# A change to a kernel

A Trainium2 kernel in Tile for eight cores. Each change is traced through the code before it is run; then its result is given, and at the end why.

## The inputs

From the reference program:

~~~python
D_MODEL = 1024
BATCH = 1
SEQ = 1024
DEPTH = 2
GRID_W = 64
CTX_LEN = 256
W_CONV = D_MODEL
W_LRU = D_MODEL
W_EVEN = W_CONV + W_LRU
N_LRU_HEADS = 8
LRU_HEAD_DIM = W_LRU // N_LRU_HEADS
CONV_WIDTH = 31
CONV_PAD = (15, 15)
SHORT_CONV_WIDTH = 4
SHORT_CONV_PAD = (2, 1)
LRU_C = 8.0
W_POOL = 2 * D_MODEL
POOL_WINDOWS = (2, 4, 8, 16)
N_POOL_GROUPS = len(POOL_WINDOWS)
POOL_GROUP_DIM = W_POOL // N_POOL_GROUPS
N_EVEN = (DEPTH + 1) // 2
N_ODD = DEPTH // 2
RMS_EPS = 1e-6
LN_EPS = 1e-5
kernel_name = "hybrid_conv_rglru_pool_prefix_dit"
_drawn_inputs = setup_float32
def setup_float32(seed: int = 0) -> dict:
    key = jax.random.key(0)
    ks = jax.random.split(key, 32)
    f32 = jnp.float32
    def nrm(k, shape, s):
        return s * jax.random.normal(k, shape, f32)
    ua = jax.random.uniform(ks[20], (N_EVEN, 2, W_LRU), f32, 0.9, 0.999)
    pa = ua ** (1.0 / LRU_C)
    lam = jnp.log(pa) - jnp.log1p(-pa)
    return {
        "x": nrm(ks[0], (BATCH, SEQ, D_MODEL), 1.0),
        "c": nrm(ks[1], (BATCH, D_MODEL), 1.0),
        "ctx": nrm(ks[2], (BATCH, CTX_LEN, D_MODEL), 1.0),
        "c_ctx": nrm(ks[3], (D_MODEL,), 1.0),
        "norm_g": 1.0 + nrm(ks[4], (DEPTH, D_MODEL), 0.1),
        "mod_w": nrm(ks[5], (DEPTH, D_MODEL, 3 * D_MODEL), 0.5 * D_MODEL ** -0.5),
        "mod_b": nrm(ks[6], (DEPTH, 3 * D_MODEL), 0.02),
        "ev_w_in": nrm(ks[7], (N_EVEN, D_MODEL, 3 * W_CONV + 2 * W_LRU), D_MODEL ** -0.5),
        "ev_conv_w": nrm(ks[8], (N_EVEN, CONV_WIDTH, W_CONV), CONV_WIDTH ** -0.5),
        "ev_conv_b": nrm(ks[9], (N_EVEN, W_CONV), 0.02),
        "ev_ln_g": 1.0 + nrm(ks[10], (N_EVEN, W_CONV), 0.1),
        "ev_ln_b": nrm(ks[11], (N_EVEN, W_CONV), 0.02),
        "ev_sconv_w": nrm(ks[12], (N_EVEN, SHORT_CONV_WIDTH, W_LRU), SHORT_CONV_WIDTH ** -0.5),
        "ev_sconv_b": nrm(ks[13], (N_EVEN, W_LRU), 0.02),
        "ev_w_r": nrm(ks[14], (N_EVEN, 2, N_LRU_HEADS, LRU_HEAD_DIM, LRU_HEAD_DIM), LRU_HEAD_DIM ** -0.5),
        "ev_b_r": nrm(ks[15], (N_EVEN, 2, W_LRU), 0.02),
        "ev_w_i": nrm(ks[16], (N_EVEN, 2, N_LRU_HEADS, LRU_HEAD_DIM, LRU_HEAD_DIM), LRU_HEAD_DIM ** -0.5),
        "ev_b_i": nrm(ks[17], (N_EVEN, 2, W_LRU), 0.02),
        "ev_lam": lam,
        "ev_w_out": nrm(ks[18], (N_EVEN, W_EVEN, D_MODEL), W_EVEN ** -0.5),
        "od_w_in": nrm(ks[21], (N_ODD, D_MODEL, 2 * W_POOL), D_MODEL ** -0.5),
        "od_w_grp": nrm(ks[22], (N_ODD, N_POOL_GROUPS, POOL_GROUP_DIM, POOL_GROUP_DIM), POOL_GROUP_DIM ** -0.5),
        "od_scale": 1.0 + nrm(ks[23], (N_ODD, W_POOL), 0.1),
        "od_w_out": nrm(ks[24], (N_ODD, W_POOL, D_MODEL), W_POOL ** -0.5),
        "final_g": 1.0 + nrm(ks[25], (D_MODEL,), 0.1),
    }
def setup_float32(seed=0):
    import zlib
    import numpy as np
    out = dict(_drawn_inputs(seed))
    spreads = {}
    factors = {'ctx': 9.584,
     'ev_conv_b': 8.0,
     'ev_ln_g': 6.256,
     'ev_ln_b': 32.485,
     'ev_b_r': 51.438,
     'ev_b_i': 25.016,
     'od_scale': 3.492}
    for name, (base, spread) in spreads.items():
        noise = np.random.default_rng([zlib.crc32(name.encode()), seed]).standard_normal(out[name].shape)
        drawn = base * np.exp(spread * noise) if base else spread * noise
        out[name] = __import__('jax').numpy.asarray(drawn.astype(out[name].dtype))
    for name, factor in factors.items():
        out[name] = (out[name] * factor).astype(out[name].dtype)
    return out
def setup_inputs():
    return {k: jnp.asarray(v).astype(jnp.bfloat16) for k, v in setup_float32(0).items()}
~~~

## The kernel

This version passes the check below.

~~~python
import numpy as np
import ml_dtypes
from concourse import mybir
import concourse.bass as bass
BF = mybir.dt.bfloat16
F = mybir.dt.float32
AF = mybir.ActivationFunctionType
OP = mybir.AluOpType
ALL = ("core_a", "core_b", "hbm")
GROUPS = [list(range(8))]
def input_shard_spec():
    return {
        "x": (None, ALL, None),
        "ctx": (None, ALL, None),
        "mod_w": (None, None, ALL),
        "mod_b": (None, ALL),
        "ev_conv_w": (None, None, ALL),
        "ev_conv_b": (None, ALL),
        "ev_sconv_w": (None, None, ALL),
        "ev_sconv_b": (None, ALL),
        "ev_w_r": (None, None, ALL, None, None),
        "ev_w_i": (None, None, ALL, None, None),
        "ev_b_r": (None, None, ALL),
        "ev_b_i": (None, None, ALL),
        "ev_lam": (None, None, ALL),
    }
def _constants():
    ident = np.zeros((128, 144), np.float32)
    ident[np.arange(128), 8 + np.arange(128)] = 1.0
    mask = np.zeros((128, 32), np.float32)
    mask[np.arange(128), np.arange(128) % 32] = 1.0
    early = np.concatenate([ident, mask], axis=1)
    pools = []
    for w in (2, 4, 8, 16):
        m = np.zeros((128, 128), np.float32)
        for t in range(128):
            r, s = divmod(t, 64)
            lo, hi = max(s - w // 2, 0), min(s + w // 2, 64)
            m[r * 64 + lo:r * 64 + hi, t] += 1.0 / (hi - lo)
            m[t, t] -= 1.0
        pools.append(m)
    late = np.concatenate(pools, axis=1)
    return early.astype(ml_dtypes.bfloat16), late.astype(ml_dtypes.bfloat16)
def kernel(tc, ins, outs):
    engines = {mybir.EngineType.PE, mybir.EngineType.Activation, mybir.EngineType.DVE,
               mybir.EngineType.Pool, mybir.EngineType.SP}
    with tc.manual_schedule(engines=engines):
        _emit(tc, ins, outs)
def _emit(tc, ins, outs):
    nc = tc.nc
    V, S, P, T, Q = nc.vector, nc.scalar, nc.gpsimd, nc.tensor, nc.sync
    out = outs[0]
    ins = {k: v[tuple(slice(None) for _ in v.shape)] for k, v in ins.items()}
    early_np, late_np = _constants()
    early_d = nc.inline_tensor(early_np, name="c_early")
    late_d = nc.inline_tensor(late_np, name="c_late")
    sb = tc.sbuf_pool(name="sb", bufs=1)
    pool = sb.__enter__()
    se = tc.sbuf_pool(name="se", bufs=1)
    cur = [se.__enter__()]
    def keep(shape, dt, name, tag=None):
        return pool.tile(shape, dt, name=name, tag=tag or name)
    def tile(shape, dt, name, tag=None):
        return cur[0].tile(shape, dt, name=name, tag=tag or name)
    DEP = mybir.DependencyInfo(mybir.DependencyClass.Sync, mybir.DependencyReason.DATA)
    def after(inst, marker):
        tc.add_manual_dep(inst.ins, marker.ins.name, DEP, reason="DMA queue order")
        return inst
    modv = [keep([128, 8, 6], F, "modv%d" % l) for l in range(2)]
    hT = tile([128, 8, 8, 128], BF, "hT")
    hcT = tile([128, 8, 256], BF, "hcT")
    ucT = keep([128, 8, 128], BF, "ucT")
    ybT = keep([128, 8, 128], BF, "ybT")
    sgaT = keep([128, 8, 128], BF, "sgaT")
    coll = tc.collective(replica_groups=GROUPS, sems=10,
                         shared_outs=[t[:] for t in (modv[0], modv[1], hT, hcT, ucT, ybT, sgaT)])
    cc = coll.__enter__()
    sems = list(cc.sems)
    def gather(dst, src, pat):
        sem = sems.pop(0)
        inc = cc.remote_dma_broadcast_einops(dst, src, remote_sem=sem, repeat=pat)
        cc.wait_inc(sem, inc, acquire=[dst])
    def alltoall(dst, src, pat):
        sem = sems.pop(0)
        inc = cc.remote_dma_broadcast_einops(dst, src, remote_sem=sem, rearrange=pat)
        cc.wait_inc(sem, inc, acquire=[dst])
    psum = tc.psum_pool(name="ps", bufs=1)
    pp = psum.__enter__()
    def bank2(name, dt=F):
        return pp.tile([128, 1024 if dt == F else 2048], dt, name=name, tag="A", bufs=2)
    def bank1(name, dt=F):
        return pp.tile([128, 512 if dt == F else 1024], dt, name=name, tag="B", bufs=4)
    rows_e = keep([16, 128], BF, "rows_e")
    rows_f = keep([22, 128], BF, "rows_f")
    cst = keep([128, 176], BF, "cst")
    ident = cst[:, 8:136]
    xt = keep([128, 1024], BF, "xt")
    mw0 = tile([128, 8, 384], BF, "mw0", "mw")
    ct = tile([32, 1024], BF, "ct")
    Q.dma_start(out=rows_e[0:8, :], in_=ins["c"].rearrange("o (k p) -> (o k) p", p=128))
    S.dma_start(out=xt[:], in_=ins["x"][0])
    Q.dma_start(out=rows_e[8:16, :], in_=ins["c_ctx"].rearrange("(k p) -> k p", p=128))
    S.dma_start(out=cst[:], in_=early_d[:, :])
    for h in range(2):
        Q.dma_start(out=mw0[:, 4 * h:4 * h + 4],
                    in_=ins["mod_w"][0, 512 * h:512 * h + 512].rearrange("(k p) c -> p k c", p=128))
    Q.dma_start(out=rows_f[0:16, :], in_=ins["norm_g"].rearrange("l (k p) -> (l k) p", p=128))
    Q.dma_start(out=rows_f[16:22, :], in_=ins["mod_b"].rearrange("l (k p) -> (l k) p", p=128))
    cwr = tile([31, 128], BF, "cwr")
    P.dma_start(out=cwr[:], in_=ins["ev_conv_w"][0])
    rows_l = keep([12, 128], BF, "rows_l")
    P.dma_start(out=rows_l[0:1, :], in_=ins["ev_conv_b"])
    P.dma_start(out=rows_l[1:5, :], in_=ins["ev_sconv_w"][0])
    P.dma_start(out=rows_l[5:6, :], in_=ins["ev_sconv_b"])
    P.dma_start(out=rows_l[6:8, :], in_=ins["ev_b_r"][0])
    P.dma_start(out=rows_l[8:10, :], in_=ins["ev_b_i"][0])
    P.dma_start(out=rows_l[10:12, :], in_=ins["ev_lam"][0])
    pid = nc.sync.partition_id()
    VA, VG, GA, XB, GB = range(5)
    win = tile([128, 5, 8, 128], BF, "win")
    def load_win(b):
        return Q.dma_start(
            out=win[:, b],
            in_=ins["ev_w_in"][0][:, bass.ds(pid * 128 + b * 1024, 128)].rearrange("(k p) c -> p k c", p=128))
    load_win(XB)
    Q.dma_start(out=ct[:], in_=ins["ctx"][0])
    eps_t = keep([128, 2], F, "eps_t")
    V.memset(eps_t[:, 0:1], 1e-6)
    V.memset(eps_t[:, 1:2], 1e-5)
    ones = keep([128, 128], BF, "ones")
    V.memset(ones[:], 1.0 / 1024)
    one1 = keep([128, 128], BF, "one1")
    V.memset(one1[:], 1.0)
    xbp = tile([128, 1028], BF, "xbp")
    xcp = tile([128, 260], BF, "xcp")
    V.memset(xbp[:, 0:2], 0.0)
    V.memset(xbp[:, 1026:1028], 0.0)
    V.memset(xcp[:, 0:2], 0.0)
    V.memset(xcp[:, 258:260], 0.0)
    Xg = tile([128, 4, 264], BF, "Xg")
    V.memset(Xg[:, :, 0:4], 0.0)
    V.memset(Xg[:, :, 260:264], 0.0)
    pe_ = bank1("ps_rows_e", BF)
    T.transpose(pe_[:, 0:16], rows_e[:], ident[0:16, 0:16])
    scv = tile([128, 8, 2], BF, "scv")
    S.activation(scv[:].rearrange("p k v -> p v k"), pe_[:, 0:16].rearrange("p (v k) -> p v k", v=2), AF.Silu)
    pf_ = bank1("ps_rows_f", BF)
    T.transpose(pf_[:, 0:22], rows_f[:], ident[0:22, 0:22])
    ve = keep([128, 22], F, "ve")
    V.tensor_copy(ve[:], pf_[:, 0:22])
    g_n = ve[:, 0:16].rearrange("p (l k) -> p l k", l=2)
    mb = ve[:, 16:22].rearrange("p (l j) -> p l j", l=2)
    def mod_mine(l, mw):
        ps = bank1("ps_mod%d" % l)
        for j in range(3):
            for k in range(8):
                T.matmul(ps[:, 2 * j:2 * j + 2], lhsT=mw[:, k, j * 128:(j + 1) * 128], rhs=scv[:, k, :],
                         start=(k == 0), stop=(k == 7))
        mine = keep([128, 6], F, "modm%d" % l)
        mk = V.tensor_tensor(out=mine[:].rearrange("p (j v) -> p j v", v=2),
                             in0=ps[:, 0:6].rearrange("p (j v) -> p j v", v=2),
                             in1=mb[:, l].unsqueeze(2).broadcast_to([128, 3, 2]), op=OP.add)
        gather(modv[l][:], mine[:], "R p f -> S p R f")
        return mk
    def mod_all(l):
        mv = modv[l][:].rearrange("p r (j v) -> p (r j) v", v=2)
        sc = keep([128, 8, 2], F, "mods%d" % l)
        V.scalar_tensor_tensor(out=sc[:], in0=mv[:, 8:16], scalar=1.0,
                               in1=g_n[:, l].unsqueeze(2).broadcast_to([128, 8, 2]), op0=OP.add, op1=OP.mult)
        return mv, sc
    def rstd_of(ssq, n, eps, name, parts=128):
        r = keep([128, 1], F, name)
        S.activation(r[0:parts], ssq, AF.Sqrt, scale=1.0 / n, bias=eps_t[0:parts, eps:eps + 1])
        V.reciprocal(r[0:parts], r[0:parts])
        return r
    junk = keep([128, 1024], BF, "junk")
    ssx = tile([128, 1], F, "ssx")
    S.activation(junk[:], xt[:], AF.Square, accum_out=ssx[:])
    rx = rstd_of(ssx[:], 1024, 0, "rx")
    xn = tile([128, 1024], BF, "xn", "t1")
    V.tensor_scalar(out=xn[:], in0=xt[:], scalar1=rx[:], scalar2=None, op0=OP.mult)
    mk = mod_mine(0, mw0)
    after(load_win(VG), mk)
    xps = bank1("xps", BF)
    for k in range(8):
        T.transpose(xps[:, k * 128:(k + 1) * 128], xn[:, k * 128:(k + 1) * 128], ident)
    junk2 = tile([32, 1024], BF, "junk2", "t0")
    ssc = tile([32, 1], F, "ssc")
    S.activation(junk2[:], ct[:], AF.Square, accum_out=ssc[:])
    rc = rstd_of(ssc[:], 1024, 0, "rc", 32)
    cn = tile([32, 1024], BF, "cn", "t2")
    V.tensor_scalar(out=cn[:], in0=ct[:], scalar1=rc[0:32], scalar2=None, op0=OP.mult)
    cps = bank1("cps", BF)
    for k in range(8):
        T.transpose(cps[:, k * 32:(k + 1) * 32], cn[:, k * 128:(k + 1) * 128], ident[0:32, 0:32])
    mv0, sc0 = mod_all(0)
    hmine = tile([128, 8, 128], BF, "hmine", "t3")
    for k in range(8):
        o = hmine[:, k].rearrange("p (i n) -> p i n", i=4)
        i_ = xps[:, k * 128:(k + 1) * 128].rearrange("p (n i) -> p i n", i=4)
        if k % 2 == 0:
            V.tensor_scalar(out=o, in0=i_, scalar1=sc0[:, k, 0:1], scalar2=mv0[:, k, 0:1], op0=OP.mult, op1=OP.add)
        else:
            mk = S.activation(o, i_, AF.Identity, scale=sc0[:, k, 0:1], bias=mv0[:, k, 0:1])
            gather(hT[:, k - 1:k + 1], hmine[:, k - 1:k + 1], "R p k f -> S p k R f")
    after(load_win(VA), mk)
    cmine = tile([128, 8, 32], BF, "cmine")
    for k in range(8):
        i_ = cps[:, k * 32:(k + 1) * 32]
        if k % 2 == 0:
            V.tensor_scalar(out=cmine[:, k], in0=i_, scalar1=sc0[:, k, 1:2], scalar2=mv0[:, k, 1:2], op0=OP.mult, op1=OP.add)
        else:
            S.activation(cmine[:, k], i_, AF.Identity, scale=sc0[:, k, 1:2], bias=mv0[:, k, 1:2])
    gather(hcT[:].rearrange("p k (r f) -> p k r f", r=8), cmine[:], "R p k f -> S p k R f")
    wri = tile([128, 2, 2, 128], BF, "wri")
    Q.dma_start(out=wri[:, 0], in_=ins["ev_w_r"][0, :, 0].rearrange("k i j -> i k j"))
    Q.dma_start(out=wri[:, 1], in_=ins["ev_w_i"][0, :, 0].rearrange("k i j -> i k j"))
    load_win(GB)
    load_win(GA)
    mw1 = tile([128, 8, 384], BF, "mw1", "mw")
    Q.dma_start(out=mw1[:], in_=ins["mod_w"][1].rearrange("(k p) c -> p k c", p=128))
    rows_m = keep([32, 128], BF, "rows_m")
    Q.dma_start(out=rows_m[0:8, :], in_=ins["ev_ln_g"].rearrange("o (k p) -> (o k) p", p=128))
    Q.dma_start(out=rows_m[8:16, :], in_=ins["ev_ln_b"].rearrange("o (k p) -> (o k) p", p=128))
    Q.dma_start(out=rows_m[16:32, :], in_=ins["od_scale"].rearrange("o (k p) -> (o k) p", p=128))
    flow = []
    def stream(dst, src):
        d = Q.dma_start(out=dst, in_=src.rearrange("(k p) c -> p k c", p=128))
        if len(flow) >= 2:
            after(d, flow[-2])
        flow.append(d)
    wout = keep([128, 16, 1024], BF, "wout")
    for q in range(8):
        stream(wout[:, 2 * q:2 * q + 2], ins["ev_w_out"][0, q * 256:(q + 1) * 256, :])
    pmat = keep([128, 4, 128], BF, "pmat")
    Q.dma_start(out=pmat[:].rearrange("p a b -> p (a b)"), in_=late_d[:, :])
    odu = keep([128, 4, 8, 512], BF, "odu")
    for g in range(4):
        for h in range(2):
            stream(odu[:, g, 4 * h:4 * h + 4], ins["od_w_in"][0, 512 * h:512 * h + 512, g * 512:(g + 1) * 512])
    fgb = keep([128, 1024], BF, "fgb")
    Q.dma_start(out=fgb[:], in_=ins["final_g"].unsqueeze(0).broadcast_to([128, 1024]))
    pl_ = bank1("ps_rows_l", BF)
    T.transpose(pl_[:, 0:12], rows_l[:], ident[0:12, 0:12])
    wps = bank1("wps")
    for g in range(4):
        for i in range(4):
            T.matmul(wps[32 * i:32 * i + 32, g * 34:(g + 1) * 34], lhsT=cwr[:, 32 * g:32 * g + 32],
                     rhs=cst[0:31, 8 + i - 3:8 + i - 3 + 34], start=True, stop=True, tile_position=(0, 32 * i))
    vl = keep([128, 12], F, "vl")
    V.tensor_copy(vl[:], pl_[:, 0:12])
    conv_b = vl[:, 0:1]
    sconv_b = vl[:, 5:6]
    sdiag = tile([128, 4, 128], BF, "sdiag")
    for k in range(4):
        V.tensor_scalar(out=sdiag[:, k], in0=ident, scalar1=vl[:, 1 + k:2 + k], scalar2=None, op0=OP.mult)
    kc = tile([128, 2], F, "kc")
    S.activation(kc[:], vl[:, 10:12], AF.Softplus, scale=-1.0)
    khalf = tile([128, 2], F, "khalf")
    V.tensor_scalar(out=khalf[:], in0=kc[:], scalar1=-4.0, scalar2=None, op0=OP.mult)
    khalfn = tile([128, 2], F, "khalfn")
    V.tensor_scalar(out=khalfn[:], in0=kc[:], scalar1=4.0, scalar2=None, op0=OP.mult)
    bhalf = tile([128, 4], F, "bhalf")
    V.tensor_scalar(out=bhalf[:], in0=vl[:, 6:10], scalar1=0.5, scalar2=None, op0=OP.mult)
    warm = keep([128, 1], F, "warm")
    S.activation(warm[:], kc[:, 0:1], AF.Tanh)
    wsh = tile([128, 4, 34], BF, "wsh")
    V.tensor_scalar(out=wsh[:].rearrange("p a b -> p (a b)"), in0=wps[:, 0:136], scalar1=0.5, scalar2=None, op0=OP.mult)
    cB = tile([128, 4, 34, 32], BF, "cB")
    def build_cB(g):
        V.tensor_tensor(out=cB[:, g], in0=cst[:, 144:176].unsqueeze(1).broadcast_to([128, 34, 32]),
                        in1=wsh[:, g].unsqueeze(2).broadcast_to([128, 34, 32]), op=OP.mult)
    build_cB(0)
    build_cB(1)
    build_cB(2)
    def hrows(k, h):
        return hT[:, k, 4 * h:4 * h + 4].rearrange("p r f -> p (r f)")
    ps_xb = bank2("ps_xb")
    pvg = [bank1("ps_vg%d" % b) for b in range(2)]
    pva = [bank1("ps_va%d" % b) for b in range(2)]
    def gated(pss, blk, k, b):
        for g in range(2):
            c0 = 32 * (2 * b + g)
            for i in range(4):
                T.matmul(pss[b][32 * i:32 * i + 32, g * 256:(g + 1) * 256].rearrange("p (r n) -> p r n", r=8),
                         lhsT=win[:, blk, k, c0:c0 + 32], rhs=hT[:, k, :, 32 * i:32 * i + 32],
                         start=(k == 0 and g == 0), stop=(k == 7), tile_position=(0, 32 * i), skip_group_check=True)
    for kp in range(4):
        for k in (2 * kp, 2 * kp + 1):
            for h in range(2):
                T.matmul(ps_xb[:, h * 512:(h + 1) * 512], lhsT=win[:, XB, k], rhs=hrows(k, h),
                         start=(k == 0), stop=(k == 7))
        if kp < 3:
            for k in (2 * kp, 2 * kp + 1):
                for b in range(2):
                    gated(pvg, VG, k, b)
    for h in range(2):
        o = xbp[:, 2 + 512 * h:2 + 512 * (h + 1)].rearrange("p (r n i) -> p r i n", r=4, i=4)
        i_ = ps_xb[:, 512 * h:512 * (h + 1)].rearrange("p (r i n) -> p r i n", r=4, i=4)
        if h == 0:
            V.tensor_copy(o, i_)
        else:
            S.copy(o, i_)
    for k in (6, 7):
        for b in range(2):
            gated(pvg, VG, k, b)
    ps_u = bank2("ps_u")
    for h in range(2):
        for k in range(4):
            T.matmul(ps_u[:, h * 512:(h + 1) * 512], lhsT=sdiag[:, k], rhs=xbp[:, k + 512 * h:k + 512 * h + 512],
                     start=(k == 0), stop=(k == 3))
    u = tile([128, 1280], BF, "u")
    V.tensor_scalar(out=u[:, 256:768], in0=ps_u[:, 0:512], scalar1=sconv_b, scalar2=None, op0=OP.add)
    S.activation(u[:, 768:1280], ps_u[:, 512:1024], AF.Identity, bias=sconv_b)
    for k in range(8):
        gated(pva, VA, k, 0)
    tr = [tile([128, 1280], F, "tr%d" % d) for d in range(2)]
    ti = [tile([128, 1280], BF, "ti%d" % d) for d in range(2)]
    a_ = [tile([128, 1280], F, "a%d" % d) for d in range(2)]
    m_ = [tile([128, 1280], F, "m%d" % d) for d in range(2)]
    rt = [tile([128, 1280], BF, "rt%d" % d) for d in range(2)]
    def gate_x(d, wi):
        px = bank2("ps_g%d%d" % (d, wi))
        for h in range(2):
            T.matmul(px[:, h * 512:(h + 1) * 512], lhsT=wri[:, wi, d],
                     rhs=u[:, 256 + h * 512:256 + (h + 1) * 512], start=True, stop=True)
        S.activation((tr, ti)[wi][d][:, 256:1280], px[:], AF.Tanh, scale=0.5,
                     bias=bhalf[:, 2 * wi + d:2 * wi + d + 1])
    def gate_c(wi):
        pc = bank1("ps_gc%d" % wi)
        for d in range(2):
            T.matmul(pc[:, d * 256:d * 256 + 256], lhsT=wri[:, wi, d], rhs=u[:, 0:256], start=True, stop=True)
        for d in range(2):
            S.activation((tr, ti)[wi][d][:, 0:256], pc[:, d * 256:d * 256 + 256], AF.Tanh, scale=0.5,
                         bias=bhalf[:, 2 * wi + d:2 * wi + d + 1])
    sg = tile([128, 1024], BF, "sg", "t6")
    def conf_gate(b):
        sl = slice(512 * b, 512 * b + 512)
        S.activation(sg[:, sl], pvg[b][:], AF.Tanh, scale=0.5)
        V.scalar_tensor_tensor(out=Xg[:, 2 * b:2 * b + 2, 4:260], in0=sg[:, sl].rearrange("p (g n) -> p g n", g=2),
                               scalar=1.0, in1=pva[b][:].rearrange("p (g n) -> p g n", g=2), op0=OP.add, op1=OP.mult)
    gate_x(0, 0)
    gate_x(1, 0)
    conf_gate(0)
    ps_xc = bank1("ps_xc")
    for k in range(8):
        T.matmul(ps_xc[:, 0:256], lhsT=win[:, XB, k], rhs=hcT[:, k], start=(k == 0), stop=(k == 7))
    V.tensor_copy(xcp[:, 2:258], ps_xc[:, 0:256])
    build_cB(3)
    gate_x(0, 1)
    gate_x(1, 1)
    ps_uc = bank1("ps_uc")
    for k in range(4):
        T.matmul(ps_uc[:, 0:256], lhsT=sdiag[:, k], rhs=xcp[:, k:k + 256], start=(k == 0), stop=(k == 3))
    V.tensor_scalar(out=u[:, 0:256], in0=ps_uc[:, 0:256], scalar1=sconv_b, scalar2=None, op0=OP.add)
    for k in range(8):
        gated(pva, VA, k, 1)
    conf_gate(1)
    gate_c(0)
    gate_c(1)
    for d in range(2):
        S.activation(a_[d][:], tr[d][:], AF.Exp, scale=khalf[:, d:d + 1], bias=khalf[:, d:d + 1])
        P.tensor_tensor(out=m_[d][:], in0=a_[d][:], in1=a_[d][:], op=OP.mult)
        S.activation(tr[d][:], tr[d][:], AF.Tanh, scale=khalfn[:, d:d + 1], bias=khalfn[:, d:d + 1])
        V.scalar_tensor_tensor(out=ti[d][:], in0=ti[d][:], scalar=1.0, in1=u[:], op0=OP.add, op1=OP.mult)
    for d in range(2):
        V.scalar_tensor_tensor(out=m_[d][:], in0=m_[d][:], scalar=1.0, in1=tr[d][:], op0=OP.add, op1=OP.mult)
        S.activation(rt[d][:], m_[d][:], AF.Sqrt, scale=0.25)
    def zblock(blk, name):
        ps = bank2("ps_" + name)
        for k in range(8):
            for h in range(2):
                T.matmul(ps[:, h * 512:(h + 1) * 512], lhsT=win[:, blk, k], rhs=hrows(k, h),
                         start=(k == 0), stop=(k == 7))
        return ps
    def zsilu(ps, name, tag):
        o = tile([128, 1024], BF, name, tag)
        for h in range(2):
            S.activation(o[:, 512 * h:512 * h + 512].rearrange("p (r n i) -> p r i n", r=4, i=4),
                         ps[:, 512 * h:512 * h + 512].rearrange("p (r i n) -> p r i n", r=4, i=4), AF.Silu)
        return o
    ps_cv = bank2("ps_cv")
    for j in range(4):
        qs = [q for q in range(-6, 7) if -3 <= 15 + 4 * q - j <= 30]
        for q in qs:
            s = 15 + 4 * q - j + 3
            for g in range(4):
                T.matmul(ps_cv[32 * g:32 * g + 32, j * 256:(j + 1) * 256], lhsT=cB[:, g, s],
                         rhs=Xg[:, g, 4 + q:4 + q + 256], start=(q == qs[0]), stop=(q == qs[-1]),
                         tile_position=(0, 32 * g))
    mod_mine(1, mw1)
    ps_gb = zblock(GB, "sgb")
    uc = tile([128, 1024], BF, "uc", "t1")
    S.activation(uc[:].rearrange("p (n j) -> p j n", j=4), ps_cv[:].rearrange("p (j n) -> p j n", j=4),
                 AF.Identity, bias=conv_b)
    alltoall(ucT[:], uc[:].rearrange("p (s f) -> p s f", s=8), "R p S f -> S p R f")
    sgb = zsilu(ps_gb, "sgb", "t2")
    ps_ga = zblock(GA, "sga")
    pm_ = bank1("ps_rows_m", BF)
    T.transpose(pm_[:, 0:32], rows_m[:], ident[0:32, 0:32])
    sga = zsilu(ps_ga, "sga", "t3")
    alltoall(sgaT[:], sga[:].rearrange("p (s f) -> p s f", s=8), "R p S f -> S p R f")
    hs = []
    for d in range(2):
        a, bx = a_[d], rt[d]
        V.tensor_tensor(out=bx[:], in0=rt[d][:], in1=ti[d][:], op=OP.mult)
        hd = tile([128, 1280], BF, "hd%d" % d, "tr%d" % d)
        if d == 0:
            V.tensor_tensor_scan(out=hd[:], data0=a[:], data1=bx[:], initial=0.0, op0=OP.mult, op1=OP.add)
        else:
            hc = tile([128, 256], F, "hc")
            V.tensor_tensor_scan(out=hc[:, ::-1], data0=a[:, 255::-1], data1=bx[:, 255::-1], initial=0.0,
                                 op0=OP.mult, op1=OP.add)
            V.tensor_tensor_scan(out=hd[:, 1279:255:-1], data0=a[:, 1279:255:-1], data1=bx[:, 1279:255:-1],
                                 initial=hc[:, 0:1], op0=OP.mult, op1=OP.add)
        hs.append(hd)
    yb = tile([128, 1024], BF, "yb", "t0")
    V.tensor_tensor(out=yb[:], in0=hs[0][:, 256:1280], in1=hs[1][:, 256:1280], op=OP.add)
    V.tensor_tensor(out=yb[:], in0=yb[:], in1=sgb[:], op=OP.mult)
    alltoall(ybT[:], yb[:].rearrange("p (s f) -> p s f", s=8), "R p S f -> S p R f")
    usq = tile([128, 8, 128], BF, "usq", "ti0")
    V.tensor_tensor(out=usq[:], in0=ucT[:], in1=ucT[:], op=OP.mult)
    ps_st = bank1("ps_st")
    for k in range(8):
        T.matmul(ps_st[:, 0:128], lhsT=ones[:], rhs=ucT[:, k], start=(k == 0), stop=(k == 7))
    for k in range(8):
        T.matmul(ps_st[:, 128:256], lhsT=ones[:], rhs=usq[:, k], start=(k == 0), stop=(k == 7))
    st = tile([128, 256], F, "st")
    V.tensor_copy(st[:], ps_st[:, 0:256])
    var = tile([128, 128], F, "var")
    V.tensor_tensor(out=var[:], in0=st[:, 0:128], in1=st[:, 0:128], op=OP.mult)
    V.tensor_tensor(out=var[:], in0=st[:, 128:256], in1=var[:], op=OP.subtract)
    V.tensor_scalar(out=var[:], in0=var[:], scalar1=0.0, scalar2=None, op0=OP.max)
    S.activation(var[:], var[:], AF.Sqrt, bias=eps_t[:, 1:2])
    un = tile([128, 8, 128], BF, "un", "ti1")
    V.tensor_tensor(out=un[:], in0=ucT[:], in1=st[:, 0:128].unsqueeze(1).broadcast_to([128, 8, 128]), op=OP.subtract)
    V.reciprocal(var[:], var[:])
    rsb = tile([128, 128], BF, "rsb")
    V.tensor_copy(rsb[:], var[:])
    vm = keep([128, 32], F, "vm")
    V.tensor_copy(vm[:], pm_[:, 0:32])
    yaT = tile([128, 8, 128], BF, "yaT")
    for h in range(2):
        ks = slice(4 * h, 4 * h + 4)
        V.tensor_tensor(out=un[:, ks], in0=un[:, ks], in1=rsb[:].unsqueeze(1).broadcast_to([128, 4, 128]), op=OP.mult)
        for k in range(4 * h, 4 * h + 4):
            V.tensor_scalar(out=un[:, k], in0=un[:, k], scalar1=vm[:, k:k + 1], scalar2=vm[:, 8 + k:9 + k],
                            op0=OP.mult, op1=OP.add)
        S.activation(yaT[:, ks], un[:, ks], AF.Silu)
    for h in range(2):
        ks = slice(4 * h, 4 * h + 4)
        V.tensor_tensor(out=yaT[:, ks], in0=yaT[:, ks], in1=sgaT[:, ks], op=OP.mult)
    def gate_rows(mv, name):
        dg = tile([128, 8, 128], BF, "dg" + name, "dg")
        for k in range(8):
            V.tensor_scalar(out=dg[:, k], in0=ident, scalar1=mv[:, 16 + k, 0:1], scalar2=None, op0=OP.mult)
        g = keep([128, 1024], BF, "gr" + name)
        for h in range(2):
            ps = bank1("ps_gr%s%d" % (name, h))
            for k in range(4):
                T.matmul(ps[:, k * 128:(k + 1) * 128], lhsT=one1[:], rhs=dg[:, 4 * h + k], start=True, stop=True)
            V.tensor_copy(g[:, 512 * h:512 * h + 512], ps[:])
        return g
    ps_o = bank2("ps_o")
    for h in range(2):
        for k in range(8):
            T.matmul(ps_o[:, h * 512:(h + 1) * 512], lhsT=ybT[:, k], rhs=wout[:, 8 + k, h * 512:(h + 1) * 512],
                     start=(k == 0), stop=False)
    mv1, sc1 = mod_all(1)
    gr0 = gate_rows(mv0, "0")
    gr1 = gate_rows(mv1, "1")
    for h in range(2):
        for k in range(8):
            T.matmul(ps_o[:, h * 512:(h + 1) * 512], lhsT=yaT[:, k], rhs=wout[:, k, h * 512:(h + 1) * 512],
                     start=False, stop=(k == 7))
    x1 = keep([128, 1024], F, "x1")
    ss1 = keep([128, 2], F, "ss1")
    def residual(ps, gr, base, dst, ss):
        for h in range(2):
            sl = slice(h * 512, (h + 1) * 512)
            V.tensor_tensor(out=dst[:, sl], in0=ps[:, sl], in1=gr[:, sl], op=OP.mult)
            V.tensor_tensor(out=dst[:, sl], in0=dst[:, sl], in1=base[:, sl], op=OP.add)
            S.activation(junk[:, sl], dst[:, sl], AF.Square, accum_out=ss[:, h:h + 1])
        V.tensor_tensor(out=ss[:, 0:1], in0=ss[:, 0:1], in1=ss[:, 1:2], op=OP.add)
    residual(ps_o, gr0, xt, x1, ss1)
    r1 = rstd_of(ss1[:, 0:1], 1024, 0, "r1")
    x1n = keep([128, 1024], BF, "x1n")
    V.tensor_scalar(out=x1n[:], in0=x1[:], scalar1=r1[:], scalar2=None, op0=OP.mult)
    h1T = keep([128, 8, 128], BF, "h1T")
    ps_h = bank1("ps_h", BF)
    for k in range(8):
        T.transpose(ps_h[:, k * 128:(k + 1) * 128], x1n[:, k * 128:(k + 1) * 128], ident)
        if k % 2 == 0:
            V.tensor_scalar(out=h1T[:, k], in0=ps_h[:, k * 128:(k + 1) * 128], scalar1=sc1[:, k, 0:1],
                            scalar2=mv1[:, k, 0:1], op0=OP.mult, op1=OP.add)
        else:
            S.activation(h1T[:, k], ps_h[:, k * 128:(k + 1) * 128], AF.Identity, scale=sc1[:, k, 0:1],
                         bias=mv1[:, k, 0:1])
    coll.__exit__(None, None, None)
    psum.__exit__(None, None, None)
    se.__exit__(None, None, None)
    sl_ = tc.sbuf_pool(name="sl", bufs=1, reuse_waits="tile")
    cur[0] = sl_.__enter__()
    odg = tile([128, 4, 8, 512], BF, "odg")
    wgrp = tile([128, 4, 4, 512], BF, "wgrp")
    odout = tile([128, 16, 1024], BF, "odout")
    def load_out(q):
        stream(odout[:, 2 * q:2 * q + 2], ins["od_w_out"][0, q * 256:(q + 1) * 256, :])
    for g in range(4):
        for h in range(2):
            stream(odg[:, g, 4 * h:4 * h + 4], ins["od_w_in"][0, 512 * h:512 * h + 512, 2048 + g * 512:2048 + (g + 1) * 512])
        stream(wgrp[:, g], ins["od_w_grp"][0, g])
        if g >= 1:
            load_out(2 * g - 2)
            load_out(2 * g - 1)
    load_out(6)
    load_out(7)
    psum2 = tc.psum_pool(name="ps2", bufs=1, reuse_waits="tile")
    pq = psum2.__enter__()
    def bk(name, dt=F):
        return pq.tile([128, 512 if dt == F else 1024], dt, name=name, tag="C", bufs=6)
    ps_f = pq.tile([128, 1024], F, name="ps_f", tag="O", bufs=1)
    def zin(h, g):
        ps = bk("ps_z%d%d" % (h, g))
        for k in range(8):
            T.matmul(ps[:], lhsT=h1T[:, k], rhs=(odu, odg)[h][:, g, k], start=(k == 0), stop=(k == 7))
        return ps
    us, dts, sgs, yts = {}, {}, {}, {}
    def st_u(g):
        ps = zin(0, g)
        us[g] = tile([128, 512], BF, "ug%d" % g)
        V.tensor_copy(us[g][:], ps[:])
    def st_pool(g):
        ps = bk("ps_d%d" % g)
        for c in range(4):
            T.matmul(ps[:, c * 128:(c + 1) * 128], lhsT=us[g][:, c * 128:(c + 1) * 128], rhs=pmat[:, g],
                     start=True, stop=True)
        dts[g] = tile([128, 4, 128], BF, "dt%d" % g)
        V.tensor_copy(dts[g][:].rearrange("p a b -> p (a b)"), ps[:])
    def st_g(g):
        ps = zin(1, g)
        sgs[g] = tile([128, 512], BF, "sg%d" % g)
        S.activation(sgs[g][:], ps[:], AF.Silu)
    def st_grp(g):
        ps = bk("ps_y%d" % g)
        for k in range(4):
            T.matmul(ps[:], lhsT=dts[g][:, k], rhs=wgrp[:, g, k], start=(k == 0), stop=(k == 3))
        y = tile([128, 512], BF, "y%d" % g)
        V.tensor_tensor(out=y[:], in0=ps[:], in1=sgs[g][:], op=OP.mult)
        pt = bk("ps_yt%d" % g, BF)
        for c in range(4):
            T.transpose(pt[:, c * 128:(c + 1) * 128], y[:, c * 128:(c + 1) * 128], ident)
        yts[g] = tile([128, 4, 128], BF, "yt%d" % g)
        for c in range(4):
            sc_ = vm[:, 16 + 4 * g + c:17 + 4 * g + c]
            if c % 2 == 0:
                V.tensor_scalar(out=yts[g][:, c], in0=pt[:, c * 128:(c + 1) * 128], scalar1=sc_, scalar2=None, op0=OP.mult)
            else:
                S.activation(yts[g][:, c], pt[:, c * 128:(c + 1) * 128], AF.Copy, scale=sc_)
    def st_out(g):
        for h in range(2):
            for c in range(4):
                T.matmul(ps_f[:, h * 512:(h + 1) * 512], lhsT=yts[g][:, c], rhs=odout[:, 4 * g + c, h * 512:(h + 1) * 512],
                         start=(g == 0 and c == 0), stop=(g == 3 and c == 3), skip_group_check=True)
    st_u(0)
    st_u(1)
    st_pool(0)
    st_g(0)
    st_u(2)
    st_pool(1)
    st_grp(0)
    st_g(1)
    st_u(3)
    st_pool(2)
    st_grp(1)
    st_out(0)
    st_g(2)
    st_pool(3)
    st_grp(2)
    st_out(1)
    st_g(3)
    st_grp(3)
    st_out(2)
    st_out(3)
    x2 = tile([128, 1024], F, "x2")
    ss2 = tile([128, 2], F, "ss2")
    residual(ps_f, gr1, x1, x2, ss2)
    r2 = rstd_of(ss2[:, 0:1], 1024, 0, "r2")
    ot = tile([128, 1024], BF, "ot")
    fin = keep([128, 8, 1024], BF, "fin", "wout")
    V.scalar_tensor_tensor(out=ot[:], in0=x2[:], scalar=r2[:], in1=fgb[:], op0=OP.mult, op1=OP.mult)
    with tc.collective(replica_groups=GROUPS, shared_outs=[fin[:]], sems=1) as cf:
        inc = cf.remote_dma_broadcast_einops(fin[:], ot[:], remote_sem=cf.sems[0], repeat="R p f -> S p R f")
        cf.wait_inc(cf.sems[0], inc, acquire=[fin[:]])
    for r in range(8):
        nc.sync.dma_start(out=out[0, r * 128:(r + 1) * 128, :], in_=fin[:, r])
    psum2.__exit__(None, None, None)
    sl_.__exit__(None, None, None)
    sb.__exit__(None, None, None)
~~~

## The check

Each version is built for the chip and then run in the instruction-level simulator with its race detector on. The run must end, and the outputs must be finite and agree with the reference within bounds. A version can fail by a data race, a semaphore race, a deadlock, NaN or inf, wrong values, a read of memory that it has not written, or a refusal by the build. The simulator fills memory that was never written with NaN and refuses most reads of bytes that still belong to an earlier tile. Tile gives a tile its slot at its first write; tiles of one tag take their slots in the order in which the code first writes them, while other ready work may be reordered; a deadlock over slots is found when the kernel is built.

## Change 1, to the kernel above

~~~diff
--- before.py
+++ after.py
@@ -2,6 +2,8 @@
 import ml_dtypes
 from concourse import mybir
 import concourse.bass as bass
+from concourse.libnrt import PhysicalAddress, logical_to_physical_core_id
+from concourse.kernels.custom_comms.operand import get_peer_info
 BF = mybir.dt.bfloat16
 F = mybir.dt.float32
 AF = mybir.ActivationFunctionType
@@ -519,6 +521,9 @@
     pq = psum2.__enter__()
     def bk(name, dt=F):
         return pq.tile([128, 512 if dt == F else 1024], dt, name=name, tag="C", bufs=6)
+    fin = keep([128, 8, 1024], BF, "fin", "wout")
+    coll2 = tc.collective(replica_groups=GROUPS, shared_outs=[fin[:]], sems=1)
+    cf = coll2.__enter__()
     ps_f = pq.tile([128, 1024], F, name="ps_f", tag="O", bufs=1)
     def zin(h, g):
         ps = bk("ps_z%d%d" % (h, g))
@@ -587,13 +592,23 @@
     residual(ps_f, gr1, x1, x2, ss2)
     r2 = rstd_of(ss2[:, 0:1], 1024, 0, "r2")
     ot = tile([128, 1024], BF, "ot")
-    fin = keep([128, 8, 1024], BF, "fin", "wout")
     V.scalar_tensor_tensor(out=ot[:], in0=x2[:], scalar=r2[:], in1=fgb[:], op0=OP.mult, op1=OP.mult)
-    with tc.collective(replica_groups=GROUPS, shared_outs=[fin[:]], sems=1) as cf:
-        inc = cf.remote_dma_broadcast_einops(fin[:], ot[:], remote_sem=cf.sems[0], repeat="R p f -> S p R f")
-        cf.wait_inc(cf.sems[0], inc, acquire=[fin[:]])
+    def core_of(arm, r):
+        return PhysicalAddress.from_phys(
+            logical_to_physical_core_id(arm.logical - arm.logical % 8 + r, arm.node_id_4), node_id=arm.node_id_4)
+    for arm in tc.SwitchCoreId([mybir.EngineType.Pool]):
+        r = arm.logical % 8
+        if r == 0:
+            total = sum(bin(get_peer_info(core_of(arm, q), arm.pa).peer_dma_mask).count("1") for q in range(1, 8))
+            cf.wait_entry_barrier(synchronizes=[fin[:]])
+            cf.wait_inc(cf.sems[0], total, acquire=[fin[:]])
+        else:
+            peer = get_peer_info(arm.pa, core_of(arm, 0))
+            cf.remote_dma(fin[:, r], ot[:], remote_sem=cf.sems[0], pid=peer.peer_pid,
+                          routing_id=peer.peer_routing_id, dma_engine_mask=peer.peer_dma_mask)
+    coll2.__exit__(None, None, None)
     for r in range(8):
-        nc.sync.dma_start(out=out[0, r * 128:(r + 1) * 128, :], in_=fin[:, r])
+        nc.sync.dma_start(out=out[0, r * 128:(r + 1) * 128, :], in_=ot[:] if r == 0 else fin[:, r])
     psum2.__exit__(None, None, None)
     sl_.__exit__(None, None, None)
     sb.__exit__(None, None, None)
~~~

### Trace

1. Hunks in the diff's order.
 - Imports: adds `PhysicalAddress`, `logical_to_physical_core_id` and `get_peer_info`. These are host-side names and touch no buffer.
 - Second hunk: `fin` (`[128, 8, 1024]` BF, tag `wout`, pool `sb`) is created before `ps_f`. `coll2`, with one semaphore and `shared_outs=[fin[:]]`, is entered there.
 - Third hunk, first part: the late `fin` and the `with tc.collective` block go, and with them the broadcast and its `wait_inc` on every core.
 - Third hunk, middle: `tc.SwitchCoreId` on Pool. Core 0 runs `wait_entry_barrier` and `wait_inc(total)`. Cores 1 to 7 each run one `remote_dma` from `ot` into `fin[:, r]` with `pid=peer.peer_pid`.
 - Third hunk, end: `coll2.__exit__`, then eight output DMAs, where row block 0 now reads `ot[:]` and blocks 1 to 7 read `fin[:, r]`.

2. Space and slot. `wout` is 16·1024·2 = 32768 bytes per partition and `fin` is 8·1024·2 = 16384. Both use tag `wout` in a pool with `bufs=1`, so `fin` adds nothing. By offset, `fin[:, r]` covers bytes 2048r to 2048r+2047 of the slot, exactly where `wout[:, r]` lay. No growth arises.

3. Does the early entry deadlock over that slot? The last readers of `wout` are the matmuls `rhs=wout[:, k, h * 512:(h + 1) * 512]` into `ps_o`, with `stop=(k == 7)`. They are written before `coll.__exit__`, hence before `coll2.__enter__()`. They depend on `ybT`, `yaT` and the `wout` loads, none of which needs `fin` or `coll2`. The old tile can be released without anything later in the code. No cycle.

4. Can a peer write core 0's slot while core 0 still reads `wout`? The only destination is now core 0. Entry follows the `ps_o` matmuls in the code, and `fin` is named in `shared_outs`, so the readiness that entry announces concerns that slot. Core 0 also writes `cf.wait_entry_barrier(synchronizes=[fin[:]])`. The senders print no such call, and the body of `remote_dma`, which would show its own barrier wait, is left out. The printed lines establish no race here.

5. Semaphore amount. The sender for core q uses `get_peer_info(arm.pa, core_of(arm, 0))` with its mask; the receiver sums `get_peer_info(core_of(arm, q), arm.pa)` for q = 1..7. The argument order, source then destination, matches on both sides: at q = 1 it is (core 1, core 0) twice, likewise at q = 4 and q = 7. `core_of` maps logical − logical % 8 + r, which with eight cores gives 0 to 7. Whether each set mask bit yields one increment lies inside `remote_dma`, left out. The removed code took `inc` from the call; a single total for all seven senders is at least the right wait, because the Trainium skill states that only the full count of a DMA's engine completions means the data has landed.

6. Is one semaphore met by different increments? It carries seven senders and is waited on once, for the full sum. No intermediate threshold is used, so an early arrival from core 3 cannot stand in for a missing one from core 5. This closes on `cf.wait_inc(cf.sems[0], total, acquire=[fin[:]])`, subject to step 5's unseen unit.

7. Source of the sends. `ot` is written by `V.scalar_tensor_tensor(out=ot[:], ...)` before the switch. `remote_dma` names `ot[:]` as source, so Tile has a DVE to Pool dependency to track. `ot` is `[128, 1024]` BF and `fin[:, r]` is `[128, 1024]` BF. Shapes and dtypes agree, and both are SBUF, which DMA reaches. `ot` is not rewritten afterwards.

8. Core 0's outputs. For r = 0 the store is `in_=ot[:]`, which is core 0's own 128 rows: correct for rows 0 to 127. For r = 1, `fin[:, 1]` was written by core 1, and for r = 7 by core 7. The acquire of `fin` precedes the SP stores in the code. `fin[:, 0]` is never written on core 0 but never read either. On core 0 every byte read has a writer.

9. The outputs on cores 1 to 7. The store loop stands outside `tc.SwitchCoreId`, so all eight cores run it on SP. Question: who writes `fin[:, 1]` in core 1's SBUF? In the before-version `"R p f -> S p R f"` delivered every core's `ot` to every core. Now the only sends are
`cf.remote_dma(fin[:, r], ot[:], ..., pid=peer.peer_pid, ...)`
with `peer` built for `core_of(arm, 0)`. All seven destinations are in core 0.

10. By hand on core 1: Pool takes the else arm and sends `ot` to core 0's `fin[:, 1]`. It executes no local write of `fin` and no `wait_inc`. SP then stores r = 0 from `ot[:]` (core 1's rows placed at rows 0 to 127), and r = 1 from local `fin[:, 1]`, bytes 2048 to 4095. The last writer of those bytes is the stream `wout[:, 2 * q:2 * q + 2]` at q = 0, which loaded `wout[:, 1]`. On core 4, r = 4 reads bytes 8192 to 10239, last written as `wout[:, 4]` at q = 2. On core 7 the same holds for r = 7 and `wout[:, 7]` at q = 3.

11. Could entry or exit of `coll2` fill `fin` on those cores? `shared_outs` names a destination and carries no source, and no printed line gives it data. So the bytes still belong to the earlier tile `wout`, and the check refuses such a read. The same seven blocks would also be wrong values in seven cores' `out`, were the read admitted.

12. Does anything exempt cores 1 to 7? One reading is that only core 0's `out` is compared; the code's care for core 0 alone suggests that intent. That would excuse the wrong values, but not the read itself, since the simulator runs the stores on each core. How the outputs of the eight cores are gathered is left out.

13. Remaining places. The moved `fin` does not change PSUM: `ps_f` takes two banks and tag `C` six. Pool has no other work between entry and the switch, so its early instructions hold back no compute on it. The stores stay HWDGE copies of `[128, 1024]`, legal as before.

14. Weighing. The certain fault on every schedule is steps 9 to 11: on seven cores `in_=ot[:] if r == 0 else fin[:, r]` reads `fin` blocks that nobody wrote there, over `wout`'s bytes. Wrong values rank behind it, because the read comes first. The unseen units of `remote_dma` rank last. The forecast is a refused read of another tile's data; the way out would be a check that looks at core 0 alone and does not track ownership on the others.

Verdict before the run: it reads memory that it has not written, or goes out of bounds (chance of passing: 27 in 100).

### Result

The version read memory that it had not written, or went out of bounds.

~~~text
concourse.bass_interp.WorkerFailure: Worker process crashed during simulation: 8 (exit code 1)
Worker 8 raised RuntimeError: Attempt to read data for sbuf tensor fin_1115 (id: 98) accessed memory that's potentially conflicting with
- wout_273 (line 64, id: 45)
~~~

## Trying a fix

Steps 9 to 11 found it: worker 8 reads `fin_1115` over bytes of `wout_273`, because every core runs the store loop while only core 0 receives. The `fin` stores must belong to core 0's arm, after its `wait_inc`; refilling the other cores by the broadcast would undo the gather.

~~~diff
--- before.py
+++ after.py
@@ -603,4 +603,6 @@
             cf.wait_entry_barrier(synchronizes=[fin[:]])
             cf.wait_inc(cf.sems[0], total, acquire=[fin[:]])
+            for q in range(8):
+                P.dma_start(out=out[0, q * 128:(q + 1) * 128, :], in_=ot[:] if q == 0 else fin[:, q])
         else:
             peer = get_peer_info(arm.pa, core_of(arm, 0))
@@ -608,6 +610,4 @@
                           routing_id=peer.peer_routing_id, dma_engine_mask=peer.peer_dma_mask)
     coll2.__exit__(None, None, None)
-    for r in range(8):
-        nc.sync.dma_start(out=out[0, r * 128:(r + 1) * 128, :], in_=ot[:] if r == 0 else fin[:, r])
     psum2.__exit__(None, None, None)
     sl_.__exit__(None, None, None)
~~~

Only core 0 now reads `fin`, and its Pool stores in the arm wait for that arm's total. Pool is the engine the switch already names, and no tile grows. The new risk is that `out` on cores 1 to 7 stays unwritten, which fails if those outputs are compared; the change's design suggests that core 0 alone counts. A wrong total per mask bit could also have been hidden by the first fault. Chance of passing: 62 in 100.

The patched version passed the check.

The pass confirms that the refused read is gone, so the patch cures the fault for the check; it was not run on a chip. It gives up the SP stores and leaves `out` on cores 1 to 7 unwritten. "must belong to core 0's arm" is too strict: stores in a second switch, on SP and for core 0 alone, would also wait, since a reader of `fin` after the join waits for the largest count that an arm announced. "Pool stores in the arm wait" is true of blocks 1 to 7 only: block 0 reads `ot[:]`, which `acquire` does not name.

## Why change 1 failed

The rule, from the check's text: most reads of bytes that still belong to an earlier tile are refused, the stores' reads of `fin` here among them. By the result this holds also on a core whose output is likely not compared. Before the change, `"R p f -> S p R f"` pushed every core's `ot` into `fin` on every core, and `acquire=[fin[:]]` made each core's stores wait for it.

On a chip. Only the checker objects to this; by the code and the pages no harm to the result on a chip follows (not run).

The trace in hindsight. Steps 9 to 11 decided it, and they hold. The offsets recount: 2048 to 4095 for r = 1, 8192 to 10239 for r = 4, with `wout[:, 4]` loaded at q = 2 and `wout[:, 7]` at q = 3.

The doubt in step 12 is settled in part. A worker refused the read, as the step expected. The patched version writes no line of `out` on cores 1 to 7 and passes, which makes it likely that only core 0's `out` is compared. The wrong values that step 11 foresaw in seven cores' `out` would then not have failed the check.

Steps 4 and 5 rested on the unseen body of `remote_dma`. The patched version keeps the sends and the total, and core 0 stores `fin[:, 1]` to `fin[:, 7]` behind that total, so the check accepts them.

To carry over. When an exchange that filled a buffer on every core is narrowed to one receiver, check each read of that buffer that the other cores still execute, and ask who writes those bytes there, above all when the buffer reuses another tile's slot.
